# A change to a kernel

A Trainium2 kernel in raw Bass. Each change is traced through the code before it is run; then its result is given, and at the end why.

## The inputs

From the reference program:

~~~python
D_MODEL = 1024
BATCH = 1
SEQ = 256
DEPTH = 1
GRID_W = 64
CTX_LEN = 256
MLA_HEADS = 8
MLA_Q_RANK = 256
MLA_KV_RANK = 256
MLA_NOPE = 64
MLA_ROPE = 32
MLA_V = 64
MLA_SCALE = (MLA_NOPE + MLA_ROPE) ** -0.5
Q_BLOCK = 128
RET_HEADS = 4
RET_DK = 128
RET_DV = 128
RET_CHUNK = 128
D_FF = 2816
CONV_WIDTH = 3
ROPE_BASE = 10000.0
EPS = 1e-6
MLA_WIDTH = MLA_HEADS * MLA_V
RET_WIDTH = RET_HEADS * RET_DV
MIX_WIDTH = MLA_WIDTH + RET_WIDTH
IN_SIZES = (MLA_Q_RANK, MLA_KV_RANK, MLA_ROPE, RET_HEADS * RET_DK, RET_HEADS * RET_DK, RET_WIDTH, RET_WIDTH)
IN_SPLITS = tuple(int(v) for v in np.cumsum(IN_SIZES)[:-1])
IN_COLS = int(sum(IN_SIZES))
DEPTH_2 = 2
N_A_LAYERS = DEPTH_2 // 2
N_B_LAYERS = DEPTH_2 - N_A_LAYERS
CHUNK = 128
GMLP_WIDTH = 2 * D_MODEL
GMLP_GROUPS = 16
GMLP_GROUP_DIM = GMLP_WIDTH // GMLP_GROUPS
N_HEADS = 16
HEAD_DIM = D_MODEL // N_HEADS
FFN_HIDDEN = -(-8 * D_MODEL // (3 * 256)) * 256
_drawn_inputs = setup_inputs
def setup_inputs(seed=0):
    out = dict(first_inputs(seed))
    for name, value in second_inputs(seed + 1).items():
        if name != "x":
            out[name + "_2"] = value
    return out
def setup_inputs(seed=0):
    import zlib
    import numpy as np
    out = dict(_drawn_inputs(seed))
    spreads = {}
    factors = {'g_norm1': 8.0,
     'g_q': 8.0,
     'w_uq': 2.672,
     'g_kv': 8.0,
     'g_ret': 8.0,
     'g_norm2': 8.0,
     'conv_b': 8.0,
     'g_final': 2.728,
     'ada_b_2': 2.688,
     'pre_mix_g_2': 3.007,
     'post_ffn_g_2': 2.966,
     'a_b_in_2': 64.0,
     'a_ln_g_2': 56.347,
     'a_ln_b_2': 64.0,
     'kv_ada_b_2': 8.0,
     'kv_norm_g_2': 4.241,
     'k_norm_g_2': 8.0,
     'b_q_norm_g_2': 7.738,
     'post_mix_g_2': 5.688,
     'a_b_s_2': 7.993}
    for name, (base, spread) in spreads.items():
        noise = np.random.default_rng([zlib.crc32(name.encode()), seed]).standard_normal(out[name].shape)
        drawn = base * np.exp(spread * noise) if base else spread * noise
        out[name] = __import__('jax').numpy.asarray(drawn.astype(out[name].dtype))
    for name, factor in factors.items():
        out[name] = (out[name] * factor).astype(out[name].dtype)
    return out
~~~

## The kernel

This version passes the check below. Parts that the changes do not touch are left out, as marked.

~~~python
from contextlib import ExitStack
import numpy as np
import concourse.bass as bass
from concourse import mybir
ALU = mybir.AluOpType
ACT = mybir.ActivationFunctionType
AX = mybir.AxisListType
F32 = mybir.dt.float32
F32R = mybir.dt.float32r
P = 128
TOK = 256
NT = TOK // P
# ... lines 13 to 16 left out
MLA_H, NOPE, ROPE, MLA_V = 8, 64, 32, 64
QK = NOPE + ROPE
# ... lines 19 to 21 left out
NFF = FF // P
# ... lines 23 to 25 left out
FH, FD = 16, 64
FA = FD + 2
NEG = -1.0e30
# ... lines 29 to 35 stand in the diff
for _name, _w in CONST_PARTS:
    CONST_AT[_name] = CONST_W
    CONST_W += _w
def shape_constants():
    p = np.arange(P)
    tok = np.arange(TOK)
    c = np.zeros((P, CONST_W), np.float32)
    def put(name, value):
        c[:, CONST_AT[name]:CONST_AT[name] + value.shape[1]] = value
    put("ident", np.eye(P, dtype=np.float32))
# ... lines 46 to 52 stand in the diff
        put(name, f(ang).astype(np.float32).reshape(NT, P, RDK // 2).transpose(1, 0, 2).reshape(P, -1))
    half = ROPE // 2
    inv = (np.float32(10000.0) ** (-np.arange(0, half, 2, dtype=np.float32) / np.float32(half))).astype(np.float32)
    pos = np.stack([tok // GRID_W, tok % GRID_W], 1).astype(np.float32)
    ang = (pos[:, :, None] * inv[None, None, :]).astype(np.float32)
    for name, f in (("cos_m", np.cos), ("sin_m", np.sin)):
        put(name, f(ang).astype(np.float32).reshape(NT, P, half).transpose(1, 0, 2).reshape(P, -1))
    key = (np.arange(NT)[:, None] * P + p[None, :])
    put("diff", (tok[None, None, :] - key[:, :, None]).astype(np.float32).transpose(1, 0, 2).reshape(P, -1))
# ... lines 62 to 77 left out
EVACS = 22
# ... lines 79 to 134 left out
def build(nc, a, out):
    ctx = ExitStack()
    with ctx:
        def sb(name, shape, dt=F32):
            return ctx.enter_context(nc.sbuf_tensor(name, shape, dt))
        def sem(name):
            return ctx.enter_context(nc.semaphore(name))
        con = sb("con", [P, CONST_AT["diff"]])
        col = sb("col", [P, 3 * P])
        raw = sb("raw", [P, RAW, UNIT])
        wh = sb("wh", [P, 2, UNIT], F32R)
        wl = sb("wl", [P, 2, UNIT], F32R)
        au = sb("au", [P, 2, UNIT])
        acc = sb("acc", [P, UNIT])
        x = sb("x", [P, NT, D])
        gate = sb("gate", [P, 2, D])
        postg = sb("postg", [P, D])
        hraw = sb("hraw", [P, 2, HALF])
        eps = sb("eps", [P, 1])
        junk = hraw[:, :, :].rearrange("p a c -> p (a c)")
        cs = sb("cs", [P, 24])
        cs4 = sb("cs4", [P, KD, 4], F32R)
        cs0 = sb("cs0", [P, 4])
        modf = sb("modf", [P, 2, 16, 2])
        mod = sb("mod", [P, 10, 2, KD])
        ss = sb("ss", [P, 128])
        ms = sb("ms", [P, 128])
        rt = sb("rt", [P, 128])
        rs = sb("rs", [P, 128])
        lg = sb("lg", [P, 4, 8])
        bns = sb("bns", [P, 8, 6])
        bna = sb("bna", [P, 8, 2])
        nmax = sb("nmax", [P, 32])
        psumr = sb("psumr", [P, 32])
        prec = sb("prec", [P, 32])
        credit = sb("credit", [P, 16])
        f_rows = sb("f_rows", [FH, TOK])
        bf = sb("bf", [P, FH])
        gq = sb("gq", [P, 2, FD])
# ... lines 174 to 179 stand in the diff
        h_area = sb("h_area", [P, 16 * KB // 4])
        r_at = nc.sbuf_base + (-nc.sbuf_base) % 32
        r_area = sb("r_area", [P, 64 * KB // 4])
# ... lines 183 to 205 left out
        kt_m = in_r("kt_m", 0, [QK, MLA_H, 2 * TOK])
        qt_m = in_r("qt_m", 16, [QK, MLA_H, TOK])
        v_m = in_r("v_m", 24, [P, 4, MLA_H, MLA_V])
# ... lines 209 to 211 left out
        qk_st = in_h("qk_st", 0, [P, 2, MLA_H, QK])
        prob = in_h("prob", 8, [P, 2, HALF])
        prob_t = in_h("prob_t", 12, [P, 2, HALF])
# ... lines 215 to 233 left out
        kt_f = in_r("kt_f", 0, [FA, FH, TOK])
        qt_f = in_r("qt_f", 16, [FA, FH, TOK])
# ... lines 236 to 239 left out
        ka = in_h("ka", 0, [P, NT, FH, FA])
        ksq = in_r("ksq", 0, [P, NT, D])
        q_st = in_r("q_st", 48, [P, NT, D])
        qa = in_h("qa", 0, [P, NT, FH, FA])
        qsq = in_r("qsq", 40, [P, NT, D])
        prob_f = in_h("prob_f", 0, [P, 2, 384])
        prob_ft = in_h("prob_ft", 3, [P, 2, 384])
        sg = in_r("sg", 56, [P, NT, D])
        o_f = in_r("o_f", 40, [P, NT, D])
        ps = ctx.enter_context(nc.psum_tensor("ps", [P, 8, HALF], F32))
        def const(name):
            at = CONST_AT[name]
# ... lines 252 to 258 stand in the diff
        sin_m = const("sin_m").rearrange("p (t a c) -> p t a c", t=NT, a=2)
        def column(name, first=0, k=0):
            at = COL[(name, first)] + k
            return col[:, at:at + 1]
# ... lines 263 to 268 stand in the diff
            shape[at] = n
            return ap.broadcast_to(tuple(shape))
        in_c = sem("in_c")
# ... lines 272 to 320 left out
        evac = sem("evac")
# ... lines 322 to 339 left out
        kt_ready = sem("kt_ready")
        score = sem("score")
        max_ready = sem("max_ready")
# ... lines 343 to 348 stand in the diff
        rt_evac = sem("rt_evac")
        arg_ready = sem("arg_ready")
        mask_exp = sem("mask_exp")
# ... lines 352 to 384 left out
        ft_evac = sem("ft_evac")
        fs_done = sem("fs_done")
        fm_ready = sem("fm_ready")
# ... lines 388 to 393 stand in the diff
        def k_major(w, k0, k1, c0, c1):
            return w[k0 * P:k1 * P, c0:c1].rearrange("(k p) n -> p k n", p=P)
# ... lines 396 to 403 left out
        units.append(k_major(a["w_uq"][0], 0, 2, 0, MLA_H * QK))
# ... lines 405 to 423 left out
        units.append(k_major(a["kv_w_2"], 0, KD, 2048, 2048 + FH))
# ... lines 425 to 434 left out
        for g in range(10):
            if g < 3:
                w, bias, c0 = a["w_ada"][0], a["b_ada"][0], g * 2048
            elif g < 6:
                w, bias, c0 = a["ada_w_2"][0], a["ada_b_2"][0], (g - 3) * 2048
            elif g == 6:
                w, bias, c0 = a["kv_ada_w_2"], a["kv_ada_b_2"], 0
            else:
                w, bias, c0 = a["ada_w_2"][1], a["ada_b_2"][1], (g - 7) * 2048
# ... lines 444 to 447 left out
        def _(dve):
            steps = [0]
            def link(ins):
                steps[0] += 1
                ins.then_inc(dve_step, 1)
                dve.wait_ge(dve_step, steps[0])
# ... lines 454 to 459 left out
            def ada_part(v):
                g, k = v // 8, v % 8
                dve.wait_ge(au_loaded[v % 2], 16 * (v // 2 - 2))
                at = (16 if g > 2 else 0) + k
                if k == 0:
                    dve.wait_ge(acc_biased, 16 * g)
                else:
                    dve.wait_ge(acc_step, v - 8)
                nc.vector.scalar_tensor_tensor(acc[:, :], au[:, v % 2, :], cs[:, at:at + 1], acc[:, :],
                                               ALU.mult, ALU.add).then_inc(acc_step, 1)
                taken.append(("a", v))
# ... lines 471 to 578 left out
            nc.vector.memset(nmax[:, :], 0.0).then_inc(hid_dve, CREDIT)
# ... lines 580 to 633 left out
            def rope_m(xv, t, h, first, buf):
                c, s = cos_m[:, t], sin_m[:, t]
                if h > 1:
                    c, s = bcast(c, 1, h), bcast(s, 1, h)
# ... lines 638 to 642 left out
                link(nc.vector.tensor_tensor(w[3], x2, c, ALU.mult))
                nc.vector.tensor_tensor(x1, w[0], w[1], ALU.subtract)
                return nc.vector.tensor_tensor(x2, w[2], w[3], ALU.add)
            rope_buf = rtmp.rearrange("p (j h a c) -> p j h a c", j=4, h=MLA_H, a=2)
            dve.wait_ge(in_const, 16)
            for t in range(NT):
                xv = kpe[:, t, :].rearrange("p (a c) -> p a c", a=2)
                ins = rope_m(xv, t, 1, False, rope_buf[:, :, 0])
                if t == 0:
                    link(ins)
# ... lines 653 to 657 left out
            for t in range(NT):
                dve.wait_ge(q_evac, 2 * t + 2)
                xv = qk_st[:, t, :, NOPE:QK].rearrange("p h (a c) -> p h a c", a=2)
                ins = rope_m(xv, t, MLA_H, False, rope_buf)
# ... lines 662 to 664 left out
            for t in range(4):
                for half in range(2):
                    dve.wait_ge(kv_proj, 2 * t + half + 1)
                    src = ps[:, 4 + 2 * (t % 2) + half, :].rearrange("p (h c) -> p h c", h=4)
                    dve.wait_ge(k_evac, 2 * t + half + 1)
                    nc.vector.tensor_copy(v_m[:, t, 4 * half:4 * half + 4, :], src[:, :, NOPE:]).then_inc(v_evac, 1)
# ... lines 671 to 686 stand in the diff
            link(nc.vector.reciprocal(prec[:, 0:16], psumr[:, 0:16]))
            dve.wait_ge(pv_done, 2 * MLA_H)
            for t in range(NT):
                nc.vector.tensor_tensor(o[:, t, 0:HALF].rearrange("p (h c) -> p h c", h=MLA_H),
                                        ps[:, t, :].rearrange("p (h c) -> p h c", h=MLA_H),
                                        bcast(prec[:, t:16:2], 2, MLA_V), ALU.mult)
# ... lines 693 to 695 left out
            link(nc.vector.tensor_scalar(lg[:, 2, :], lg[:, 1, :], -float(TOK), None, ALU.mult))
            dve.wait_ge(diff_loaded, 16)
            for h in range(RH):
                link(nc.vector.tensor_scalar(mask[:, h, 0:2, :], d2, lg[:, 1, 4 + h:5 + h], None, ALU.mult))
                nc.vector.scalar_tensor_tensor(mask[:, h, 0:2, :], d2, lg[:, 0, h:h + 1], mask[:, h, 0:2, :],
                                               ALU.mult, ALU.min).then_inc(arg_ready, 1)
            for h in range(RH):
                dve.wait_ge(mask_ready, h + 1)
                for half in range(2):
# ... lines 705 to 707 left out
                    bank = 4 + 2 * (h % 2) + half
                    nc.vector.tensor_tensor(pr[:, h % 2, 2 * half:2 * half + 2, :],
                                            ps[:, bank, :].rearrange("p (k t) -> p k t", k=2),
# ... lines 711 to 715 left out
            link(ins)
            for j in range(NT * RH):
                ins = nc.vector.bn_aggr(bna[:, j, :], bns[:, j, :])
            link(ins)
            rstd(R_RET, 1.0, bna[:, :, 1])
            for t in range(NT):
# ... lines 722 to 726 left out
                link(ins)
# ... lines 728 to 745 left out
            def conv(pp, c, i=None):
                more = 0 if i is None else 4 * i
                dve.wait_ge(conv_base, 2 * (pp + 1) + 2 * more)
                bank = 4 + pp % 4
# ... lines 750 to 820 left out
            for b in range(4):
                part = vg[:, :, b * HALF:(b + 1) * HALF]
                for j, op in ((4 + 2 * b, ALU.mult), (5 + 2 * b, ALU.add)):
                    dve.wait_ge(bc_loaded[j % 4], 16 * (j // 4 + 1))
                    nc.vector.tensor_tensor(part, part, bcast(bc[:, j % 4, :], 1, NT), op).then_inc(affine, 1)
# ... lines 826 to 828 left out
            for q in range(4):
                dve.wait_ge(ws_turned, q + 1)
                nc.vector.tensor_tensor(wst[:, 4 * q:4 * q + 4, :], ps[:, q, :].rearrange("p (g t) -> p g t", g=4),
                                        bcast(tri, 1, 4), ALU.mult).then_inc(wst_ready, 1)
            for b, (before, after) in enumerate((((62, 63), ()), ((64, 65), (66, 67)), ((68, 69), (70, 71)),
# ... lines 834 to 841 left out
                for q in range(2):
                    bias = bcast(bc[:, nb % 4, :].rearrange("p (g t) -> p g t", g=4)[:, 2 * q:2 * q + 2, :], 2, NT)
# ... lines 844 to 879 left out
            for t in range(NT):
                c = R_AT[R_KH] + t * FH
                nc.vector.tensor_tensor(ka[:, t, :, 0:FD], k_st[:, t, :].rearrange("p (h c) -> p h c", h=FH),
                                        bcast(rs[:, c:c + FH], 2, FD), ALU.mult).then_inc(k_scaled, 1)
# ... lines 884 to 889 left out
            link(nc.vector.tensor_tensor(z, ps[:, 4, TOK:TOK + 32].rearrange("p (t h) -> p t h", t=NT),
                                         bcast(bf[:, :], 1, NT), ALU.add))
# ... lines 892 to 895 left out
            link(nc.vector.tensor_tensor(gq[:, 0, :], gq[:, 0, :], gq[:, 1, :], ALU.mult))
            link(nc.vector.tensor_scalar(gq[:, 0, :], gq[:, 0, :], FD ** -0.5, None, ALU.mult))
# ... lines 898 to 902 left out
            link(nc.vector.tensor_copy(dcum[:, :, :], ps[:, 5, 0:32].rearrange("p (t h) -> p t h", t=NT)))
# ... lines 904 to 916 left out
            for t in range(NT):
                c = R_AT[R_QH] + t * FH
                to = qa[:, t, :, 0:FD]
                link(nc.vector.tensor_tensor(to, q_st[:, t, :].rearrange("p (h c) -> p h c", h=FH),
                                             bcast(rs[:, c:c + FH], 2, FD), ALU.mult))
                nc.vector.tensor_tensor(to, to, bcast(gq[:, 0, :], 1, FH), ALU.mult)
            nc.vector.memset(qa[:, :, :, FD + 1:FD + 2], 1.0)
            nc.vector.tensor_copy(qa[:, :, :, FD], dcum[:, :, :]).then_inc(qa_ready, 1)
            take(WO)
            turned_heads(qt_f, 8)
# ... lines 927 to 957 stand in the diff
            evac_low(N_FOX, hl, hh, (2, 3))
            take(WO + 3)
# ... lines 960 to 965 left out
        def _(act):
            def hi_part(u, i=None):
# ... lines 968 to 974 left out
                nc.scalar.activation(wh[:, s % 2, 0:n], raw[:, u % RAW, 0:n], ACT.Copy).then_inc(hi_done, 1)
            def front_high(u):
# ... lines 977 to 981 left out
                nc.scalar.activation(wh[:, s % 2, 0:D], raw[:, u % RAW, 0:D], ACT.Copy).then_inc(hi_first, 1)
                nc.scalar.activation(wh[:, s % 2, D:], raw[:, u % RAW, D:], ACT.Copy).then_inc(hi_done, 1)
            def squares(r, pieces, sqj=junk, first=0):
                for j, src in enumerate(pieces, first):
# ... lines 986 to 989 left out
                    nc.scalar.activation(sqj[:, 0:n], src, ACT.Square, accum_out=ss[:, c:c + 1]).then_inc(sq_done, 1)
# ... lines 991 to 994 left out
            def row_root(r, t, split=False):
                c = R_AT[r]
                if not split:
                    act.wait_ge(sq_done, SQ_BASE[r] + t + 1)
                    nc.scalar.activation(rt[:, c + t:c + t + 1], ss[:, c + t:c + t + 1], ACT.Sqrt, scale=1.0 / D,
                                         bias=eps[:, :]).then_inc(rt_ready, 1)
                else:
                    act.wait_ge(sq_done, SQ_BASE[r] + 3)
                    nc.scalar.activation(rt[:, c + 2:c + 3], ss[:, c + 1:c + 2], ACT.Identity, scale=1.0 / D,
                                         bias=eps[:, :]).then_inc(beta_ready, 1)
                    links[0] += 1
                    act.wait_ge(beta_ready, links[0])
                    nc.scalar.activation(rt[:, c + 1:c + 2], ss[:, c + 2:c + 3], ACT.Sqrt, scale=1.0 / D,
                                         bias=rt[:, c + 2:c + 3]).then_inc(rt_ready, 1)
# ... lines 1009 to 1030 left out
            def evac_high(n, hi, pairs):
                for j in pairs:
# ... lines 1033 to 1040 left out
                    nc.scalar.activation(hi[:, k, :], hraw[:, 0, at:at + TOK], ACT.Copy).then_inc(t_hi, 1)
                    act.wait_ge(d_raw, 4 * n + j + 1)
                    nc.scalar.activation(hi[:, k + 1, :], hraw[:, 1, at:at + TOK], ACT.Copy).then_inc(t_hi, 1)
            def mod1_high(i):
# ... lines 1045 to 1048 left out
                nc.scalar.activation(wh[:, i % 2, :], mod1_w[k], ACT.Copy).then_inc(m_hi, 1)
# ... lines 1050 to 1059 left out
            nc.scalar.activation(cs0[:, 0:2], cs[:, 0:16:8], ACT.Copy).then_inc(cs_ready, 1)
# ... lines 1061 to 1076 left out
            for q in range(2, 4):
                nc.scalar.activation(m1[0:4, q * HALF:(q + 1) * HALF], ps[0:4, q, :], ACT.Copy).then_inc(m1_act, 1)
# ... lines 1079 to 1082 left out
            def take_evac(out_, src, fn=ACT.Copy):
                nc.scalar.activation(out_, src, fn).then_inc(evac, 1)
# ... lines 1085 to 1087 left out
            for t in range(4):
                if t < NT:
                    take_evac(cqkv[:, t, :], ps[:, (6, 1)[t], 0:256])
                bank = (7, 2, 4, 5)[t]
# ... lines 1092 to 1094 left out
            act.wait_ge(evac, 10)
# ... lines 1096 to 1116 left out
            for kc in range(2):
                act.wait_ge(c_turned, 1)
                nc.scalar.activation(cqt[:, kc, :], ps[:, 2, kc * TOK:(kc + 1) * TOK], ACT.Copy,
                                     scale=column("g_q", 0, kc)).then_inc(ct_ready, 1)
            for kc in range(2):
                act.wait_ge(c_turned, 2 + kc)
                nc.scalar.activation(ckt[:, kc, :], ps[:, (1, 3)[kc], :], ACT.Copy,
                                     scale=column("g_kv", 0, kc)).then_inc(ct_ready, 1)
            for t in range(NT):
                for part, (h0, h1) in enumerate(((0, 5), (5, 8))):
                    act.wait_ge(q_proj, 2 * t + part + 1)
                    nc.scalar.activation(qk_st[:, t, h0:h1, :],
                                         ps[:, 4 + 2 * t + part, 0:(h1 - h0) * QK].rearrange("p (h c) -> p h c",
                                                                                              h=h1 - h0),
                                         ACT.Copy).then_inc(q_evac, 1)
            for q in range(4):
                act.wait_ge(q_turned, 2)
                nc.scalar.activation(qt_m[:, 2 * q:2 * q + 2, :],
                                     ps[0:QK, q, :].rearrange("p (h t) -> p h t", h=2), ACT.Copy,
                                     scale=MLA_SCALE).then_inc(qt_ready, 1)
            def turn_keys(t):
                for half in range(2):
                    act.wait_ge(k_turned, 2 * t + half + 1)
                    nc.scalar.activation(kt_m[:, 4 * half:4 * half + 4, t * P:(t + 1) * P],
                                         ps[0:QK, 2 * (t % 2) + half, :].rearrange("p (h c) -> p h c", h=4),
                                         ACT.Copy).then_inc(kt_ready, 1)
            hi_part(14)
            for t in range(4):
                for half in range(2):
# ... lines 1146 to 1151 left out
                    nc.scalar.activation(qk_st[:, t % 2, 4 * half:4 * half + 4, 0:NOPE], src[:, :, 0:NOPE],
                                         ACT.Copy).then_inc(k_evac, 1)
                if t >= 1:
                    turn_keys(t - 1)
# ... lines 1156 to 1167 stand in the diff
                    dst = rqt[:, 2 * q:2 * q + 2, :]
                    src = ps[:, 4 + q, :].rearrange("p (h t) -> p h t", h=2)
                    nc.scalar.activation(dst, src, ACT.Copy).then_inc(rt_evac, 1)
                else:
                    bank = (6, 7, 2, 3)[q - 2]
                    nc.scalar.activation(rkt[:, q - 2, :], ps[:, bank, :], ACT.Copy, scale=RDK ** -0.5)\
                        .then_inc(rt_evac, 1)
            for h in range(RH):
# ... lines 1176 to 1178 left out
                nc.scalar.activation(mask[:, h, 0:2, :], mask[:, h, 0:2, :], ACT.Exp)
                nc.scalar.activation(mask[:, h, 2:4, :], diff[:, :, :], ACT.Exp, scale=lg[:, 0, h:h + 1],
                                     bias=lg[:, 2, h:h + 1])
                nc.scalar.activation(mt[:, :, :], diff[:, :, :], ACT.Exp, scale=lg[:, 1, 4 + h:5 + h],
                                     bias=lg[:, 2, 4 + h:5 + h]).then_inc(mask_exp, 1)
# ... lines 1184 to 1196 left out
            def ffn(f):
# ... lines 1198 to 1206 left out
                def first_step(pp, i=None):
                    more = 0 if i is None else 4 * i
                    c, bank = pp % 2, 4 + pp % 4
                    if f == 0:
                        up_wait(pp, i)
                        act.wait_ge(hid_pool, pp - 1 + CREDIT + more)
                        for half in range(2):
                            nc.scalar.activation(hu[:, c, half, :], ps[:, bank, half * TOK:(half + 1) * TOK],
                                                 ACT.Identity, scale=at_("conv_w", 0, 44 + half * NFF + pp, i),
                                                 bias=at_("conv_b", 0, half * NFF + pp, i)).then_inc(conv_base, 1)
                    else:
                        up_wait(pp, i)
                        act.wait_ge(hid_dve, NFF * (f - 1) + pp - 1 + CREDIT + more)
                        nc.scalar.activation(sl[:, c, :], ps[:, bank, 0:TOK], ACT.Silu).then_inc(silu_done, 1)
# ... lines 1221 to 1225 left out
                def high_step(pp, i=None):
# ... lines 1227 to 1232 left out
                    nc.scalar.activation(dst, hid[:, pp % 2:pp % 2 + 1, :], ACT.Copy).then_inc(gh_done, 1)
# ... lines 1234 to 1275 left out
            for b, (before, after) in enumerate((((62, 63), ()), ((64, 65), (66, 67)), ((68, 69), (70, 71)),
# ... lines 1277 to 1284 left out
                nc.scalar.activation(yh[:, b % 2], yr[:, :, :], ACT.Copy).then_inc(yh_ready, 1)
# ... lines 1286 to 1310 left out
            nc.scalar.activation(f_rows[:, :], ps[0:FH, 4, 0:TOK], ACT.Copy).then_inc(f_copied, 1)
            def turned_heads(to, base):
                for q in range(0, 8, 2):
                    act.wait_ge(f_turned, base + q + 1)
                    nc.scalar.activation(to[:, 2 * q:2 * q + 2, :],
                                         ps[0:FA, 4 + q % 4, :].rearrange("p (h t) -> p h t", h=2), ACT.Copy)\
                        .then_inc(act_step, 1)
            z, az, e1, mn, ln, ls = (fz[:, j] for j in range(6))
            for b in range(4):
# ... lines 1320 to 1325 left out
                for t in range(NT):
                    dst = q_st if b < 2 else sg
                    take_evac(dst[:, t, (b % 2) * HALF:(b % 2 + 1) * HALF], ps[:, 2 * (b % 2) + t, :],
                              ACT.Copy if b < 2 else ACT.Sigmoid)
                if b == 0:
                    act.wait_ge(f_pre, 1)
                    nc.scalar.activation(e1, az, ACT.Exp, scale=-1.0).then_inc(f_act, 1)
                    act.wait_ge(f_pre, 2)
                    nc.scalar.activation(ln, e1, ACT.Ln).then_inc(f_act, 1)
                if b == 2:
                    root(R_QH)
# ... lines 1337 to 1351 stand in the diff
            hi_part(WO + 3)
            root_table()
            front_high(WO + 4)
# ... lines 1355 to 1359 left out
        def _(pe):
            def three(to, lh, ll, rh, rl, start, stop):
                nc.tensor.matmul(to, lh, rh, start=start, stop=False, skip_group_check=True)
                nc.tensor.matmul(to, lh, rl, start=False, stop=False, skip_group_check=True)
                return nc.tensor.matmul(to, ll, rh, start=False, stop=stop, skip_group_check=True)
# ... lines 1365 to 1370 left out
            def turn(n, src):
                for t in range(NT):
                    for b in range(4):
# ... lines 1374 to 1379 left out
                        for q in range(2):
                            k = 4 * (b // 2) + b % 2 + 2 * q
                            at = q * TOK + t * P
                            ins = nc.tensor.transpose(ps[:, TURN_BANKS[n][b], at:at + P], src[:, t, k * P:(k + 1) * P],
                                                      ident)
# ... lines 1385 to 1441 left out
            nc.tensor.transpose(ps[:, 6, 0:24], vrow[0:24, 0, :], ident[0:24, 0:24]).then_inc(c_cols, 1)
            pe.wait_ge(cs_ready, 3)
            for k in range(KD):
                if k in SPLIT:
# ... lines 1446 to 1448 left out
                    for q in range(4):
                        qc = slice(q * HALF, (q + 1) * HALF)
                        nc.tensor.matmul(ps[0:4, q, :], cs4[:, k, :], wh[:, i % 2, qc], start=False, stop=False,
                                         skip_group_check=True)
                        ins = nc.tensor.matmul(ps[0:2, q, :], cs4[:, k, 0:2], wl[:, i % 2, qc], start=False,
                                               stop=False, skip_group_check=True)
                else:
                    pe.wait_ge(au_loaded[k] if k < 2 else mod1_loaded[k - 2], 16)
                    for q in range(4):
                        qc = slice(q * HALF, (q + 1) * HALF)
                        if k == 0:
                            ins = nc.tensor.matmul(ps[0:4, q, :], cs0[:, :], mod1_w[k][:, qc], start=True, stop=False,
                                                   skip_group_check=True)
# ... lines 1462 to 1481 left out
            def latent_part(u, tiles):
                w_hi, w_lo = unit(u, CKV)
                k0 = 3 * u
                for kk in range(min(3, KD - k0)):
# ... lines 1486 to 1488 left out
                    for hi, lo, t in tiles:
# ... lines 1490 to 1493 left out
                        bank = (7, 2)[t] if tiles is lat else 4 + t
# ... lines 1495 to 1508 left out
            for u, tiles, banks, freed in ((3, lat + con_, (0, 3, 6, 7), 3), (5, lat + con_, (1, 2, 4, 5), 10),
                                           (7, lat, (0, 3), 12), (9, lat, (6, 7), 14)):
                pe.wait_ge(evac, freed)
# ... lines 1512 to 1514 left out
            pe.wait_ge(evac, 18)
            for n, (bank, tiles) in enumerate(((2, (0, 1)), (1, (2, 3, 4, 5)), (3, (2, 3, 4, 5)))):
                if n == 2:
                    pe.wait_ge(evac, EVACS)
# ... lines 1519 to 1538 left out
            for t in range(NT):
# ... lines 1540 to 1542 left out
                for h in range(MLA_H):
                    at = (h % 2) * TOK + t * P
                    ins = nc.tensor.transpose(ps[0:QK, h // 2, at:at + P], qk_st[:, t, h, :], ident)
# ... lines 1546 to 1548 left out
            def turn_keys(t):
# ... lines 1550 to 1555 left out
                for h in range(MLA_H):
                    ins = nc.tensor.transpose(ps[0:QK, 2 * (t % 2) + h // 4, (h % 4) * P:(h % 4 + 1) * P],
                                              qk_st[:, t % 2, h, :], ident)
# ... lines 1559 to 1572 left out
                    turn_keys(t - 1)
            turn_keys(3)
            pe.wait_ge(v_evac, 8)
# ... lines 1576 to 1604 stand in the diff
            values(2 * MLA_H - 1)
            pe.wait_ge(ret_roped, 4)
            pe.wait_ge(p_ready, 2 * MLA_H)
            for q in range(2):
                for j in range(4):
# ... lines 1610 to 1616 stand in the diff
                ins.then_inc(r_turned, 1)
            pe.wait_ge(rt_evac, 6)
            def decayed(h):
# ... lines 1620 to 1771 left out
            for b in range(4):
                if b == 2:
                    pe.wait_ge(evac, EVACS + 2)
                    extract(7)
                    pe.wait_ge(ex_taken, EX_BASE[8])
                elif b == 3:
                    pe.wait_ge(evac, EVACS + 4)
# ... lines 1779 to 1783 left out
            for k in range(KD):
                ins = three(ps[0:FH, 4, 0:TOK], w_hi[:, k, :], w_lo[:, k, :], hh[:, k, :], hl[:, k, :], k == 0,
                            k == KD - 1)
            ins.then_inc(w_used, 1)
            def queries_gates(b):
                pe.wait_ge(evac, EVACS + 6 + 2 * b)
# ... lines 1790 to 1793 left out
            def turn_heads(src, base):
                for q in range(8):
# ... lines 1796 to 1798 left out
                    for j in range(4):
                        h, t = 2 * q + j // 2, j % 2
                        ins = nc.tensor.transpose(ps[0:FA, 4 + q % 4, j * P:(j + 1) * P], src[:, t, h, :], ident)
# ... lines 1802 to 1804 left out
            for t in range(NT):
                ins = nc.tensor.transpose(ps[:, 4, TOK + t * FH:TOK + (t + 1) * FH], f_rows[:, t * P:(t + 1) * P],
                                          ident[0:FH, 0:FH])
# ... lines 1808 to 1811 left out
            nc.tensor.matmul(ps[:, 5, 0:FH], tri, ls[:, 0, :], start=True, stop=True)
            nc.tensor.matmul(ps[:, 5, FH:2 * FH], tri, ls[:, 1, :], start=True, stop=False)
            nc.tensor.matmul(ps[:, 5, FH:2 * FH], ones, ls[:, 0, :], start=False, stop=True).then_inc(cum_done, 1)
# ... lines 1815 to 1820 left out
            pe.wait_ge(qa_ready, 1)
            turn_heads(qa, 8)
            pe.wait_ge(ft_evac, 8)
# ... lines 1824 to 1849 stand in the diff
                nc.tensor.matmul(ps[:, 2 + h // 8, cc], prob_ft[:, h % 2, P:2 * P], v_f[:, 0, vv], start=True,
# ... lines 1851 to 1860 stand in the diff
            fox_values(FH - 1)
            turn(N_FOX, o_f)
            for j in range(3):
# ... lines 1864 to 1869 left out
        def _(pool):
            steps = [0]
            def link(ins):
                steps[0] += 1
                ins.then_inc(pool_step, 1)
                pool.wait_ge(pool_step, steps[0])
# ... lines 1876 to 1905 left out
            pool.dma_start(gq[:, 1, :], a["k_norm_g_2"].partition_broadcast(P)).then_inc(in_small, 16)
            load_postg(0)
            start_acc(1)
# ... lines 1909 to 1914 stand in the diff
                    xv = src[:, t, :].rearrange("p (h a c) -> p h a c", h=RH, a=2)
                    s_ = bcast(sin_r[:, t, :], 1, RH)
                    c_ = bcast(bcast(cos_r[:, t, :], 1, 2), 1, RH)
                    nc.gpsimd.tensor_tensor(rb[:, :, 0, :], xv[:, :, 1, :], s_, ALU.mult)
                    link(nc.gpsimd.tensor_tensor(rb[:, :, 1, :], xv[:, :, 0, :], s_, ALU.mult))
                    link(nc.gpsimd.tensor_tensor(xv, xv, c_, ALU.mult))
# ... lines 1921 to 1925 left out
            pool.wait_ge(pv_done, 2 * MLA_H)
# ... lines 1927 to 1972 left out
            for src, sq, base in ((k_st, ksq, EVACS + 3), (q_st, qsq, EVACS + 11)):
                if src is q_st:
                    pool.wait_ge(k_scaled, NT)
                for t in range(NT):
                    pool.wait_ge(evac, base + t)
# ... lines 1978 to 2107 left out
~~~

## The check

Each version is built for the chip and then run in the instruction-level simulator with its race detector on. The run must end, and the outputs must be finite and agree with the reference within bounds. A version can fail by a data race, a semaphore race, a deadlock, NaN or inf, wrong values, a read of memory that it has not written, or a refusal by the build. The simulator fills memory that was never written with NaN and refuses most reads of bytes that still belong to an earlier tile.

## Change 1, to the kernel above

~~~diff
--- before.py
+++ after.py
@@ -29,7 +29,7 @@
 UNIT = 2048
 RAW = 4
 HALF = 512
-CONST_PARTS = [("ident", 128), ("ones", 128), ("tri", 128), ("neg", 128), ("pick", 512), ("cos_r", 128),
+CONST_PARTS = [("ident", 128), ("ones", 128), ("tri", 128), ("neg", 128), ("cos_r", 128),
                ("sin_r", 128), ("cos_m", 32), ("sin_m", 32), ("diff", 512)]
 CONST_AT = {}
 CONST_W = 0
@@ -46,7 +46,6 @@
     put("ones", np.ones((P, P), np.float32))
     put("tri", (p[:, None] <= p[None, :]).astype(np.float32))
     put("neg", np.where(p[None, :] <= p[:, None], 0.0, NEG).astype(np.float32))
-    put("pick", np.repeat((p[:, None] == np.arange(4)[None, :]).astype(np.float32), P, axis=1))
     inv = (np.float32(10000.0) ** (-np.arange(0, RDK, 2, dtype=np.float32) / np.float32(RDK))).astype(np.float32)
     ang = (tok.astype(np.float32)[:, None] * inv[None, :]).astype(np.float32)
     for name, f in (("cos_r", np.cos), ("sin_r", np.sin)):
@@ -174,6 +173,8 @@
         fz = sb("fz", [P, 6, NT, FH])
         dcum = sb("dcum", [P, NT, FH])
         vrow = junk[:, 0:3 * P].rearrange("p (t c) -> p t c", t=3)
+        ident_r = sb("ident_r", [P, P], F32R)
+        neg_r = sb("neg_r", [P, P], F32R)
         KB = 1024
         sb("gap", [P, (864 - nc.sbuf_base) % KB // 4])
         h_at = nc.sbuf_base + (-nc.sbuf_base) % 32
@@ -252,7 +253,6 @@
             return con[:, at:at + dict(CONST_PARTS)[name]]
         ident, ones = const("ident"), const("ones")
         tri, neg = const("tri"), const("neg")
-        pick = const("pick").rearrange("p (r c) -> p r c", r=4)
         cos_r = const("cos_r").rearrange("p (t c) -> p t c", t=NT)
         sin_r = const("sin_r").rearrange("p (t c) -> p t c", t=NT)
         cos_m = const("cos_m").rearrange("p (t a c) -> p t a c", t=NT, a=2)
@@ -263,6 +263,9 @@
         def columns(name, k, n, first=0):
             at = COL[(name, first)] + k
             return col[:, at:at + n]
+        SCORE_BANKS = (4, 5, 2, 3)
+        def fox_bank(h):
+            return (4, 5, 1, 3)[h % 4] if h < 8 else (4, 5, 0, 2)[h % 4]
         def bcast(ap, at, n):
             ap = ap.unsqueeze(at)
             shape = list(ap.shape)
@@ -343,6 +346,7 @@
         p_ready = sem("p_ready")
         p_turned = sem("p_turned")
         pt_ready = sem("pt_ready")
+        pt_act = sem("pt_act")
         pv_done = sem("pv_done")
         ret_roped = sem("ret_roped")
         r_turned = sem("r_turned")
@@ -388,6 +392,9 @@
         fp_ready = sem("fp_ready")
         fp_turned = sem("fp_turned")
         fpt_ready = sem("fpt_ready")
+        fpt_act = sem("fpt_act")
+        neg_ready = sem("neg_ready")
+        fo_first = sem("fo_first")
         fpv_done = sem("fpv_done")
         fo_ready = sem("fo_ready")
         out_sent = sem("out_sent")
@@ -671,16 +678,18 @@
                 nc.vector.tensor_copy(qk_st[:, t % 2, :, NOPE:QK], bcast(kpe[:, t, :], 1, MLA_H)).then_inc(k_full, 1)
             def head_max(it):
                 dve.wait_ge(score, it + 1)
-                nc.vector.tensor_reduce(nmax[:, it:it + 1], ps[:, 4 + it % 2, :], AX.X, ALU.max,
+                nc.vector.tensor_reduce(nmax[:, it:it + 1], ps[:, SCORE_BANKS[it % 4], :], AX.X, ALU.max,
                                         negate=True).then_inc(max_ready, 1)
             head_max(0)
+            head_max(1)
             for it in range(2 * MLA_H):
-                if it + 1 < 2 * MLA_H:
-                    head_max(it + 1)
-                dve.wait_ge(p_turned, it + 1)
-                if it >= 2:
-                    dve.wait_ge(pv_done, it - 1)
-                nc.vector.tensor_copy(prob_t[:, it % 2, :], ps[:, 6 + it % 2, :]).then_inc(pt_ready, 1)
+                if it + 2 < 2 * MLA_H:
+                    head_max(it + 2)
+                if it % 2 == 0:
+                    dve.wait_ge(p_turned, it + 1)
+                    if it >= 2:
+                        dve.wait_ge(pv_done, it - 1)
+                    nc.vector.tensor_copy(prob_t[:, 0, :], ps[:, 6, :]).then_inc(pt_ready, 1)
                 if it % 4 == 3:
                     ada_part(17 + it // 4)
             dve.wait_ge(p_ready, 2 * MLA_H)
@@ -927,31 +936,42 @@
             take(WO + 1)
             def fox_max(h):
                 dve.wait_ge(fs_done, h + 1)
-                nc.vector.tensor_reduce(nmax[:, 2 * h:2 * h + 1], ps[:, 4 + h % 2, 0:P], AX.X, ALU.max, negate=True)
-                nc.vector.tensor_reduce(nmax[:, 2 * h + 1:2 * h + 2], ps[:, 4 + h % 2, P:3 * P], AX.X, ALU.max,
+                bank = fox_bank(h)
+                nc.vector.tensor_reduce(nmax[:, 2 * h:2 * h + 1], ps[:, bank, 0:P], AX.X, ALU.max, negate=True)
+                nc.vector.tensor_reduce(nmax[:, 2 * h + 1:2 * h + 2], ps[:, bank, P:3 * P], AX.X, ALU.max,
                                         negate=True).then_inc(fm_ready, 1)
-            fox_max(0)
-            for h in range(FH):
-                if h + 1 < FH:
-                    fox_max(h + 1)
-                dve.wait_ge(fp_turned, h + 1)
-                if h >= 2:
-                    dve.wait_ge(fpv_done, h - 1)
-                nc.vector.tensor_copy(prob_ft[:, h % 2, :], ps[:, 6 + h % 2, 0:384]).then_inc(fpt_ready, 1)
-                if h % 3 == 1 and h < 15:
-                    ada_part(72 + h // 3)
-            dve.wait_ge(fp_ready, 2 * FH)
-            link(nc.vector.reciprocal(prec[:, :], psumr[:, :]))
-            dve.wait_ge(fpv_done, FH)
-            dve.wait_ge(evac, EVACS + 16)
-            for t in range(NT):
-                for half in range(2):
+            def fox_half(half):
+                dve.wait_ge(fp_ready, 16 * (half + 1))
+                link(nc.vector.reciprocal(prec[:, 16 * half:16 * half + 16], psumr[:, 16 * half:16 * half + 16]))
+                dve.wait_ge(fpv_done, 8 * (half + 1))
+                for t in range(NT):
                     sums = prec[:, 16 * half + t:16 * half + 16:2]
                     to = o_f[:, t, half * HALF:(half + 1) * HALF]
                     ins = nc.vector.tensor_tensor(to.rearrange("p (h c) -> p h c", h=8),
                                                   ps[:, 2 * t + half, :].rearrange("p (h c) -> p h c", h=8),
                                                   bcast(sums, 2, FD), ALU.mult)
-                link(ins)
+                if half == 0:
+                    ins.then_inc(fo_first, 1)
+                else:
+                    link(ins)
+            fox_max(0)
+            fox_max(1)
+            for h in range(FH):
+                if h + 2 < FH:
+                    fox_max(h + 2)
+                if h % 2 == 0:
+                    dve.wait_ge(fp_turned, h + 1)
+                    if h >= 2:
+                        dve.wait_ge(fpv_done, h - 1)
+                    nc.vector.tensor_copy(prob_ft[:, 0, :], ps[:, 6, 0:384]).then_inc(fpt_ready, 1)
+                if h == 8:
+                    fox_half(0)
+                if h % 3 == 1 and h < 15:
+                    ada_part(72 + h // 3)
+            fox_half(1)
+            dve.wait_ge(evac, EVACS + 16)
+            dve.wait_ge(fo_first, 1)
+            for t in range(NT):
                 nc.vector.tensor_tensor(o_f[:, t, :], o_f[:, t, :], sg[:, t, :], ALU.mult).then_inc(xn_ready, 1)
             evac_low(N_FOX, hl, hh, (0, 1))
             take(WO + 2)
@@ -1156,12 +1176,20 @@
             turn_keys(3)
             act.wait_ge(in_small, 16 * 4)
             nc.scalar.activation(lg[:, 1, :], lg[:, 3, :], ACT.Exp).then_inc(lg_exp, 1)
+            def copy_probs(it):
+                act.wait_ge(p_turned, it + 1)
+                if it >= 2:
+                    act.wait_ge(pv_done, it - 1)
+                nc.scalar.activation(prob_t[:, 1, :], ps[:, 7, :], ACT.Copy).then_inc(pt_act, 1)
             for it in range(2 * MLA_H):
                 act.wait_ge(max_ready, it + 1)
                 if it >= 2:
                     act.wait_ge(p_turned, it - 1)
-                nc.scalar.activation(prob[:, it % 2, :], ps[:, 4 + it % 2, :], ACT.Exp, bias=nmax[:, it:it + 1],
-                                     accum_out=psumr[:, it:it + 1]).then_inc(p_ready, 1)
+                nc.scalar.activation(prob[:, it % 2, :], ps[:, SCORE_BANKS[it % 4], :], ACT.Exp,
+                                     bias=nmax[:, it:it + 1], accum_out=psumr[:, it:it + 1]).then_inc(p_ready, 1)
+                if it % 2 == 0 and it >= 2:
+                    copy_probs(it - 1)
+            copy_probs(2 * MLA_H - 1)
             for q in range(6):
                 act.wait_ge(r_turned, q + 1)
                 if q < 2:
@@ -1337,15 +1365,23 @@
                     turned_heads(kt_f, 0)
             hi_part(WO + 1)
             turned_heads(qt_f, 8)
+            def fox_copy(h):
+                act.wait_ge(fp_turned, h + 1)
+                if h >= 2:
+                    act.wait_ge(fpv_done, h - 1)
+                nc.scalar.activation(prob_ft[:, 1, :], ps[:, 7, 0:384], ACT.Copy).then_inc(fpt_act, 1)
             for h in range(FH):
                 act.wait_ge(fm_ready, h + 1)
                 if h >= 2:
                     act.wait_ge(fp_turned, h - 1)
                 for t in range(NT):
                     lo_, hi_ = (0, P) if t == 0 else (P, 3 * P)
-                    nc.scalar.activation(prob_f[:, h % 2, lo_:hi_], ps[:, 4 + h % 2, lo_:hi_], ACT.Exp,
+                    nc.scalar.activation(prob_f[:, h % 2, lo_:hi_], ps[:, fox_bank(h), lo_:hi_], ACT.Exp,
                                          bias=nmax[:, 2 * h + t:2 * h + t + 1],
                                          accum_out=psumr[:, 2 * h + t:2 * h + t + 1]).then_inc(fp_ready, 1)
+                if h % 2 == 0 and h >= 2:
+                    fox_copy(h - 1)
+            fox_copy(FH - 1)
             evac_high(N_FOX, hh, (0, 1))
             hi_part(WO + 2)
             evac_high(N_FOX, hh, (2, 3))
@@ -1576,29 +1612,30 @@
             pe.wait_ge(kt_ready, 8)
             def scores(it):
                 h, t = it // 2, it % 2
-                if it >= 2:
-                    pe.wait_ge(p_ready, it - 1)
-                nc.tensor.matmul(ps[:, 4 + it % 2, :], qt_m[:, h, t * P:(t + 1) * P], kt_m[:, h, :], start=True,
+                if it >= 4:
+                    pe.wait_ge(p_ready, it - 3)
+                nc.tensor.matmul(ps[:, SCORE_BANKS[it % 4], :], qt_m[:, h, t * P:(t + 1) * P], kt_m[:, h, :], start=True,
                                  stop=True).then_inc(score, 1)
             def turn_probs(it):
                 pe.wait_ge(p_ready, it + 1)
                 if it >= 2:
-                    pe.wait_ge(pt_ready, it - 1)
+                    pe.wait_ge(pt_act if it % 2 else pt_ready, it // 2)
                 for q in range(4):
                     ins = nc.tensor.transpose(ps[:, 6 + it % 2, q * P:(q + 1) * P],
                                               prob[:, it % 2, q * P:(q + 1) * P], ident)
                 ins.then_inc(p_turned, 1)
             def values(it):
                 h, t = it // 2, it % 2
-                pe.wait_ge(pt_ready, it + 1)
+                pe.wait_ge(pt_act if it % 2 else pt_ready, it // 2 + 1)
                 for q in range(4):
                     ins = nc.tensor.matmul(ps[:, t, h * MLA_V:(h + 1) * MLA_V], prob_t[:, it % 2, q * P:(q + 1) * P],
                                            v_m[:, q, h, :], start=(q == 0), stop=(q == 3))
                 ins.then_inc(pv_done, 1)
             scores(0)
+            scores(1)
             for it in range(2 * MLA_H):
-                if it + 1 < 2 * MLA_H:
-                    scores(it + 1)
+                if it + 2 < 2 * MLA_H:
+                    scores(it + 2)
                 turn_probs(it)
                 if it >= 1:
                     values(it - 1)
@@ -1610,7 +1647,6 @@
                     h, t = 2 * q + j // 2, j % 2
                     ins = nc.tensor.transpose(ps[:, 4 + q, j * P:(j + 1) * P], rq[:, t, h * RDK:(h + 1) * RDK], ident)
                 ins.then_inc(r_turned, 1)
-            pe.wait_ge(pt_ready, 2 * MLA_H)
             for h, bank in enumerate((6, 7, 2, 3)):
                 for t in range(4):
                     ins = nc.tensor.transpose(ps[:, bank, t * P:(t + 1) * P], rk[:, t, h * RDK:(h + 1) * RDK], ident)
@@ -1824,26 +1860,28 @@
             pe.wait_ge(act_step, 8)
             pe.wait_ge(evac, EVACS + 16)
             def fox_scores(h):
-                if h >= 2:
-                    pe.wait_ge(fp_ready, 2 * (h - 1))
-                bank = 4 + h % 2
+                if h >= 4:
+                    pe.wait_ge(fp_ready, 2 * (h - 3))
+                if h == 10:
+                    pe.wait_ge(fo_first, 1)
+                bank = fox_bank(h)
                 nc.tensor.matmul(ps[:, bank, 0:P], qt_f[:, h, 0:P], kt_f[:, h, 0:P], start=True, stop=False,
                                  skip_group_check=True)
-                nc.tensor.matmul(ps[:, bank, 0:P], ident, neg, start=False, stop=True, skip_group_check=True)
                 nc.tensor.matmul(ps[:, bank, P:3 * P], qt_f[:, h, P:2 * P], kt_f[:, h, :], start=False, stop=False,
                                  skip_group_check=True)
-                nc.tensor.matmul(ps[:, bank, 2 * P:3 * P], ident, neg, start=False, stop=True,
+                own = ps[:, bank, :].rearrange("p (a c) -> p a c", a=2)[:, :, 0:P]
+                nc.tensor.matmul(own, ident_r[:, :], bcast(neg_r[:, :], 1, 2), start=False, stop=True,
                                  skip_group_check=True).then_inc(fs_done, 1)
             def fox_turn(h):
                 pe.wait_ge(fp_ready, 2 * h + 2)
                 if h >= 2:
-                    pe.wait_ge(fpt_ready, h - 1)
+                    pe.wait_ge(fpt_act if h % 2 else fpt_ready, h // 2)
                 for q in range(3):
                     ins = nc.tensor.transpose(ps[:, 6 + h % 2, q * P:(q + 1) * P],
                                               prob_f[:, h % 2, q * P:(q + 1) * P], ident)
                 ins.then_inc(fp_turned, 1)
             def fox_values(h):
-                pe.wait_ge(fpt_ready, h + 1)
+                pe.wait_ge(fpt_act if h % 2 else fpt_ready, h // 2 + 1)
                 cc = slice((h % 8) * FD, (h % 8 + 1) * FD)
                 vv = slice(h * FD, (h + 1) * FD)
                 nc.tensor.matmul(ps[:, h // 8, cc], prob_ft[:, h % 2, 0:P], v_f[:, 0, vv], start=True, stop=True)
@@ -1851,10 +1889,12 @@
                                  stop=False)
                 nc.tensor.matmul(ps[:, 2 + h // 8, cc], prob_ft[:, h % 2, 2 * P:3 * P], v_f[:, 1, vv], start=False,
                                  stop=True).then_inc(fpv_done, 1)
+            pe.wait_ge(neg_ready, 2)
             fox_scores(0)
+            fox_scores(1)
             for h in range(FH):
-                if h + 1 < FH:
-                    fox_scores(h + 1)
+                if h + 2 < FH:
+                    fox_scores(h + 2)
                 fox_turn(h)
                 if h >= 1:
                     fox_values(h - 1)
@@ -1909,6 +1949,8 @@
             pool.wait_ge(evac, 20)
             pool.wait_ge(sq_done, SQ_BASE[R_C + 1])
             pool.wait_ge(in_const, 16)
+            nc.gpsimd.tensor_copy(ident_r[:, :], ident).then_inc(neg_ready, 1)
+            nc.gpsimd.tensor_copy(neg_r[:, :], neg).then_inc(neg_ready, 1)
             rb = rtmp_pool.rearrange("p (h a c) -> p h a c", h=RH, a=2)
             for src in (rq, rk):
                 for t in range(NT):
~~~

### Trace

1. The hunks in order.
   - `CONST_PARTS` and `shape_constants` lose "pick" (512 columns), and the `pick` view goes.
   - New SBUF tensors are `ident_r` and `neg_r`, [128,128] F32R.
   - New `SCORE_BANKS = (4, 5, 2, 3)` and `fox_bank`: (4,5,1,3) for h<8, (4,5,0,2) from h=8.
   - New semaphores are `pt_act`, `fpt_act`, `neg_ready` and `fo_first`.
   - Vector, MLA: maxima run two ahead, and only even `prob_t` copies remain there.
   - Vector, fox: the same shape, plus `fox_half(0)` at h==8 and `fox_half(1)` after the loop.
   - Scalar: odd copies `copy_probs` and `fox_copy`.
   - Tensor, MLA: scores two ahead over four banks, and one `pt_ready` wait removed.
   - Tensor, fox: scores two ahead, a `fo_first` wait at h==10, one F32R mask matmul and a `neg_ready` wait.
   - Pool: two copies that fill `ident_r` and `neg_r`.

2. Space and layout. `con` loses 512·4 = 2048 bytes per partition, and the new tensors add 2·512 = 1024. The net is −1024. The gap expression `(864 - nc.sbuf_base) % KB` is unchanged by a shift of 1024, so the areas move together. Growth is negative, so no total is needed. The lines that load the constants are left out. Those printed use `CONST_AT` by name.

3. MLA score banks. Could banks 2 and 3 still hold key transposes? `turn_keys` used banks 0 to 3, and the Tensor engine waits `kt_ready` 8 before the scores, which covers all eight evacuations. Value sums go to `ps[:, t, ...]`, banks 0 and 1, disjoint from 2 and 3. For reuse, scores(4) goes to bank 4 and waits `p_ready` 1, the exp of it=0. That exp waited `max_ready` 1, so the maximum has been read too. At the last one, scores(15), bank 3, waits `p_ready` 12, the exp of it=11, bank 3. This closes.

4. MLA probability copies. Even `it` goes Vector, bank 6, `prob_t` slot 0, `pt_ready`. Odd `it` goes Scalar, bank 7, slot 1, `pt_act`.
   - turn_probs(2) waits `pt_ready` 1 (copy 0), and turn_probs(3) waits `pt_act` 1 (copy 1).
   - values(1) waits `pt_act` 1, and values(14) waits `pt_ready` 8.
   - Slot reuse: copy 2 waits `pv_done` 1, and copy 3 waits `pv_done` 2.

   The two engines use different banks.

5. Does the MLA pipeline stall? Scalar order is exp0, exp1, exp2, copy1, exp3, exp4, copy3. exp2 needs `max_ready` 3 and `p_turned` 1. Vector's head_max(2) comes in its trip 0 before copy 0 and needs score 3, which the Tensor engine issues in its trip 0 with no `p_ready` wait. turn(0) follows. copy1 needs `p_turned` 2, from trip 1. Tensor trip 2 has scores(4), turn(2) on `p_ready` 3, then values(1) on `pt_act` 1; exp2 precedes copy1, so both are met. A middle trip, it=8: scores(10) needs `p_ready` 7, already given by exp6. At the end, copy_probs(15) needs `p_turned` 16 and `pv_done` 14. values(13) is issued in trip 14, before turn(15). It runs through.

6. The removed `pe.wait_ge(pt_ready, 2 * MLA_H)` guarded banks 6 and 7 before the `rk` transposes. values(15) now waits `pt_act` 8, and values(14) waited `pt_ready` 8, both earlier on the same queue. `p_ready` 16 covers banks 2 to 5. The removal closes.

7. The mask operands. Pool writes `ident_r` and `neg_r` after `in_const` 16 with `neg_ready` 1 and 2, and the Tensor engine waits 2 before scores(0). SBUF to SBUF is legal for Pool. `own` is bank columns (a=2, c=256) cut to 0:128 and 256:384, the same two regions the old pair masked. The first matmul has `start=True` and clears the bits of the whole bank, the second covers 128:384 and overwrites there, and the mask then adds on set bits. Per the Trainium skill's PSUM page, that is the accumulate rule. Rounding −1e30 to F32R leaves it hugely negative, and ones and zeros are exact. The Trainium skill does not say that a step-0 moving operand is barred.

8. Fox banks for h<8. values(0..7) write banks 0 and 2, and scores use 4, 5, 1, 3, so they are disjoint. Earlier readers of banks 1 and 3 were the query and gate evacuations, covered by `evac` EVACS + 16. For h≥8, values write 1 and 3. fox_values(8) is issued in Tensor trip 9, after turn(9) has waited `p_ready`'s fox counterpart `fp_ready` 20, so scores(7) in bank 3 has been read. Scores for h=10 and 11 use banks 0 and 2, which hold the first half's values, hence the new wait.

9. Who gives `fo_first`? The only printed increment is `if half == 0: ins.then_inc(fo_first, 1)` in `fox_half(0)`, called on Vector at `if h == 8:`. The Tensor engine waits for it in `if h == 10: pe.wait_ge(fo_first, 1)`. The question is whether Vector can reach that call while the Tensor engine stands there.

   Tensor trips, from the loop:
   - trip 6: scores(8), turn(6), values(5).
   - trip 7: scores(9), turn(7), values(6).
   - trip 8: scores(10) first, which waits `fo_first` 1; turn(8) and values(7) come after.

   On arrival there, `fs_done` can reach 10 (scores 0 to 9), `fp_turned` 8, and `fpv_done` 7 (values 0 to 6, one increment each on the last matmul).

   Vector trips:
   - trip 7: fox_max(9) on `fs_done` 10, met.
   - trip 8: `fox_max(h + 2)` = fox_max(10), whose `dve.wait_ge(fs_done, h + 1)` asks for 11.

   The eleventh increment belongs to the mask matmul of scores(10), behind the `fo_first` wait. Vector therefore stops before `fox_half(0)`, and the Tensor engine stops before scores(10).

10. Might another value break the cycle? Even if Vector passed fox_max(10), the even copy of trip 8 asks `fp_turned` 9, which is turn(8), after scores(10) on the Tensor queue. Past that, `fox_half(0)` asks `dve.wait_ge(fpv_done, 8)`, which needs values(7), also after scores(10). Three separate waits on Vector's way to `fo_first` depend on Tensor instructions queued behind the waiting one. No schedule avoids it: a wait holds its own queue, and each of these counts comes only from the Tensor engine's later instructions.

11. Remaining places. The Scalar engine in fox trip 8 runs exp(8) on `fm_ready` 9 and fox_copy(7) on `fp_turned` 8 and `fpv_done` 6, all met. Then exp(9) needs `fm_ready` 10 and `fp_turned` 8, met. exp(10) needs `fm_ready` 11 and never gets it. `fox_half(0)` itself would be sound on `fp_ready` 16 and `fpv_done` 8, and its multiply reads banks 0 and 2 before any later score could write them. These do not matter once the engines have stopped.

12. Weighing. The MLA part, the constants, the F32R mask and the removed wait close on printed lines. The fox pipeline stalls on every schedule at the tenth-head prefetch: the Tensor engine waits on `fo_first` for scores(10), while Vector waits on `fs_done` 11 before it can give `fo_first`. A small residual risk of an earlier build refusal lies in the broadcast F32R operand, with no line or rule that points to it. The forecast is a hang in the fox attention loop.

Verdict before the run: it deadlocks (chance of passing: 2 in 100).

### Result

The version deadlocked.

~~~text
DeadlockException: Deadlock detected!
simulate(): machine quiescent with 17 timeline(s) still parked — deadlock:
  Core 0: PE waits for DVE, DVE waits for PE.
  The program has branches, so an instruction said to be still to come may never run.
  Core 0: PE is stuck at I-8232 (Matmult, kernel.py:1868): fo_first (Sem235) is 0 and must be >= 1. DVE I-1666 (TensorTensor, kernel.py:950) would add 1, but comes 7 instructions after I-1656, where DVE is stuck.
  Core 0: DVE is stuck at I-1656 (TensorReduce, kernel.py:940): fs_done (Sem228) is 10 and must be >= 11. PE I-8234 (Matmult, kernel.py:1873) would add 1, but comes 2 instructions after I-8232, where PE is stuck; 5 more instructions would add to it.
  Core 0: PL is stuck at I-10511 (FusedRegOps, just before kernel.py:1986): gh_done (Sem204) is 44 and must be >= 45. ACT I-3492 (Activation, kernel.py:1261) would add 1, but comes 96 instructions after I-3344, where ACT is stuck; 9 more instructions would add to it.
  Core 0: SP is stuck at I-10305 (DMACopy, kernel.py:2062): acc_step
~~~

## Trying a fix

Step 9 found this: PE holds scores(10) for `fo_first` 1, at 0; DVE holds fox_max(10) for `fs_done` 11, at 10. As step 10 adds, `fox_half(0)` needs values(7). Both queues must therefore change order; the PL line and the cut SP line name other, parked engines.

~~~diff
--- before.py
+++ after.py
@@ -958,4 +958,6 @@
             fox_max(1)
             for h in range(FH):
+                if h == 8:
+                    fox_half(0)
                 if h + 2 < FH:
                     fox_max(h + 2)
@@ -965,6 +967,4 @@
                         dve.wait_ge(fpv_done, h - 1)
                     nc.vector.tensor_copy(prob_ft[:, 0, :], ps[:, 6, 0:384]).then_inc(fpt_ready, 1)
-                if h == 8:
-                    fox_half(0)
                 if h % 3 == 1 and h < 15:
                     ada_part(72 + h // 3)
@@ -1894,9 +1894,11 @@
             fox_scores(1)
             for h in range(FH):
-                if h + 2 < FH:
+                if h + 2 < FH and h != 8:
                     fox_scores(h + 2)
                 fox_turn(h)
                 if h >= 1:
                     fox_values(h - 1)
+                if h == 8:
+                    fox_scores(h + 2)
             fox_values(FH - 1)
             turn(N_FOX, o_f)
~~~

In trip 8 the Tensor engine issues turn(8) and values(7) before scores(10). Turn(8) needs `fp_ready` 18 and `fpt_ready` 4, values(7) needs `fpt_act` 4; all come without scores(10). Vector then meets `fpv_done` 8, gives `fo_first`, and reaches fox_max(10). Counts and space stay as they were. The remaining risk is a later fault that the stop hid, likely around the early write of `o_f` or the left-out output turn. Chance of passing: 86 in 100.

The patched version passed the check.

The pass confirms that scores(10), issued after values(7), and `fox_half(0)`, called before fox_max(10), cure the deadlock; the patched version was not run on a chip. For head 10 it gives up the prefetch ahead of turn(8). "Both queues must therefore change order" is too strong: the order could stay if `fox_bank` kept head 10 out of banks 0 and 2, with reuse waits to match. The forecast's doubts about `o_f` and the output turn rested partly on left-out lines.

## Why change 1 failed

The rule comes from the code: each engine's queue stops at an unmet wait, so a count must not depend on an instruction queued behind the wait for it. Before the change, fox scores used banks 4 and 5 alone, apart from the value sums in banks 0 to 3. The sums were evacuated after the loop, and no score waited for that.

A chip would hang too: the Trainium skill's page on hangs names unsatisfiable semaphore waits as a cause. That was not run.

The trace in hindsight. Step 9 decided it, and step 10 rightly adds `fp_turned` 9 and `fpv_done` 8 as further blocked counts. Step 11's remark that `fox_half(0)` would itself be sound also holds. The patched version passed with the MLA pipeline, the two-region mask, the broadcast F32R operand and the dropped `pt_ready` wait unchanged, so the simulator check accepts all of them, the broadcast operand that steps 7 and 12 left in doubt included. Step 2 left the constant loading to left-out lines.

To carry over. When work is issued further ahead into a buffer that another engine must empty first, list what each engine has issued at the new wait. Then check that the emptying engine needs nothing queued behind that wait before it gives the awaited count.
